# A change to a kernel

A Trainium2 kernel in raw Bass. Each change is traced through the code before it is run; then its result is given, and at the end why.

## The inputs

From the reference program:

~~~python
D_MODEL = 1024
BATCH = 1
SEQ = 256
DEPTH = 2
N_HEADS = 8
HEAD_DIM = 64
V_HEAD_DIM = 2 * HEAD_DIM
ATTN_QK_W = N_HEADS * 2 * HEAD_DIM
ATTN_V_W = N_HEADS * V_HEAD_DIM
Q_BLOCK = 128
CONV_W = 1024
CONV_K = 3
NUM_BUCKETS = 32
MAX_DISTANCE = 128
FF_DENSE = 2816
N_EXPERTS = 8
TOP_K = 2
FF_EXPERT = 3584
RMS_EPS = 1e-6
IN_W = 2 * ATTN_QK_W + ATTN_V_W + 3 * CONV_W + 2 * D_MODEL
N_DENSE_LAYERS = (DEPTH + 1) // 2
N_MOE_LAYERS = DEPTH // 2
kernel_name = "hybrid_diffattn_shortconv_moe_trunk"
_drawn_inputs = setup_inputs
def setup_inputs(seed: int = 0) -> dict:
    key = jax.random.key(seed)
    ks = jax.random.split(key, 17)
    f32 = jnp.float32
    nrm = lambda k, shape, s: (jax.random.normal(k, shape, f32) * s)
    x = jax.random.normal(ks[0], (BATCH, SEQ, D_MODEL), f32)
    rel_bias = nrm(ks[1], (NUM_BUCKETS, N_HEADS), 0.5)
    mix_norm_g = 1.0 + nrm(ks[2], (DEPTH, D_MODEL), 0.02)
    w_in = nrm(ks[3], (DEPTH, D_MODEL, IN_W), D_MODEL ** -0.5)
    lam_qk = nrm(ks[4], (DEPTH, 4, HEAD_DIM), 0.1)
    subln_g = 1.0 + nrm(ks[5], (DEPTH, V_HEAD_DIM), 0.02)
    conv_w = nrm(ks[6], (DEPTH, CONV_K, CONV_W), CONV_K ** -0.5)
    w_o_attn = nrm(ks[7], (DEPTH, ATTN_V_W, D_MODEL), ATTN_V_W ** -0.5)
    w_o_conv = nrm(ks[8], (DEPTH, CONV_W, D_MODEL), CONV_W ** -0.5)
    w_o = nrm(ks[9], (DEPTH, D_MODEL, D_MODEL), D_MODEL ** -0.5)
    ffn_norm_g = 1.0 + nrm(ks[10], (DEPTH, D_MODEL), 0.02)
    dense_w_gate_up = nrm(ks[11], (N_DENSE_LAYERS, D_MODEL, 2 * FF_DENSE), D_MODEL ** -0.5)
    dense_w_down = nrm(ks[12], (N_DENSE_LAYERS, FF_DENSE, D_MODEL), FF_DENSE ** -0.5)
    router_w = nrm(ks[13], (N_MOE_LAYERS, D_MODEL, N_EXPERTS), D_MODEL ** -0.5)
    expert_w_gate_up = nrm(ks[14], (N_MOE_LAYERS, N_EXPERTS, D_MODEL, 2 * FF_EXPERT), D_MODEL ** -0.5)
    expert_w_down = nrm(ks[15], (N_MOE_LAYERS, N_EXPERTS, FF_EXPERT, D_MODEL), FF_EXPERT ** -0.5)
    final_norm_g = 1.0 + nrm(ks[16], (D_MODEL,), 0.02)
    return {"x": x, "rel_bias": rel_bias, "mix_norm_g": mix_norm_g, "w_in": w_in,
            "lam_qk": lam_qk, "subln_g": subln_g, "conv_w": conv_w,
            "w_o_attn": w_o_attn, "w_o_conv": w_o_conv, "w_o": w_o,
            "ffn_norm_g": ffn_norm_g, "dense_w_gate_up": dense_w_gate_up,
            "dense_w_down": dense_w_down, "router_w": router_w,
            "expert_w_gate_up": expert_w_gate_up, "expert_w_down": expert_w_down,
            "final_norm_g": final_norm_g}
def setup_inputs(seed=0):
    import zlib
    import numpy as np
    out = dict(_drawn_inputs(seed))
    spreads = {}
    factors = {}
    for name, (base, spread) in spreads.items():
        noise = np.random.default_rng([zlib.crc32(name.encode()), seed]).standard_normal(out[name].shape)
        drawn = base * np.exp(spread * noise) if base else spread * noise
        out[name] = __import__('jax').numpy.asarray(drawn.astype(out[name].dtype))
    for name, factor in factors.items():
        out[name] = (out[name] * factor).astype(out[name].dtype)
    return out
~~~

## The kernel

This version passes the check below. Parts that the changes do not touch are left out, as marked.

~~~python
import math
from contextlib import ExitStack
import concourse.bass as bass
from concourse import mybir
P = 128
F32 = mybir.dt.float32
F32R = mybir.dt.float32r
I32 = mybir.dt.int32
ALU = mybir.AluOpType
ACT = mybir.ActivationFunctionType
AX = mybir.AxisListType.X
D = 1024
SEQ = 256
TT = SEQ // P
KC = D // P
HEADS = 8
HD = 64
NBUCKETS = 32
EPS = 1e-6
DEPTH = 2
FF = 2816
FE = 3584
EXPERTS = 8
CHUNK = 512
HALF = 2048
RAW = 6
SPLIT = 3
FFW = 256
FSTEPS = FF // FFW
MSTEPS = FE // CHUNK
SLOTS = 4
COLS = EXPERTS + SLOTS
# ... lines 33 to 38 stand in the diff
BLOCK_HALVES = 6 * MSTEPS
CYCLES = BLOCK_HALVES // RAW
MIX0 = (0, MIX_HALVES + DENSE_HALVES)
DENSE0 = MIX_HALVES
MOE0 = 2 * MIX_HALVES + DENSE_HALVES
UNIT = [("q", 0), ("k", 0), ("v", 0), ("q", 1), ("k", 1), ("v", 1), ("ch", 0), ("cc", 0), ("cb", 0),
        ("ch", 1), ("cc", 1), ("cb", 1), ("ga", 0), ("ga", 1), ("gc", 0), ("gc", 1),
        ("conv", 0), ("conv", 1), ("attn", 0), ("attn", 1), ("wo", 0), ("wo", 1)]
UNITS = len(UNIT)
W_IN_COL = {"q": 0, "k": D, "v": 2 * D, "ch": 3 * D, "cb": 4 * D, "cc": 5 * D, "ga": 6 * D, "gc": 7 * D}
S_CONV, S_ATTN, S_WO = (2 * UNIT.index((kind, 0)) for kind in ("conv", "attn", "wo"))
def unit_of(s):
    return (s // 2, s % 2) if s < S_WO else (UNITS - 2 + s % 2, (s - S_WO) // 2)
def last_half(u):
    return 2 * u + 1 if u < UNITS - 2 else MIX_HALVES - UNITS + u
def mixer_jobs():
    jobs = {s: [] for s in range(MIX_HALVES + 1)}
    for h in range(HEADS):
        a = 8 + 3 * h
        jobs[a].append(("scores", h))
        jobs[a + 2].append(("turn_w", h))
        jobs[a + 3].append(("values", h))
        jobs[a + 6].append(("turn_a", h))
    for s in jobs:
        jobs[s].sort(key=lambda j: ["scores", "turn_a", "values", "turn_w"].index(j[0]))
    for s, job in {2: ("turn_qk", 0), 4: ("turn_qk", 1), 9: ("turn_qk", 2), 10: ("turn_qk", 3),
                   16: ("turn_u", 0), 19: ("turn_b", 0), 22: ("turn_u", 1), 25: ("turn_b", 1),
                   38: ("turn_m", 0), 40: ("turn_m", 1)}.items():
        jobs[s].append(job)
    return jobs
JOBS = mixer_jobs()
JOB_BANKS = {"scores": (4, 5), "turn_w": (6,), "values": (7,), "turn_a": (6,),
             "turn_qk": (4, 5), "turn_u": (4, 5), "turn_b": (4, 5), "turn_m": (6, 7)}
# ... lines 72 to 84 left out
ACT_ROWS = {(layer, u): 2 * (6 * layer + i + 1) for layer in range(DEPTH) for i, u in enumerate(ROW_UNITS)}
# ... lines 86 to 90 left out
def build(nc, x, rel_bias, mix_norm_g, lam_qk, subln_g, conv_w, ffn_norm_g, router_w, final_norm_g,
          mix_slabs, dense_slabs, expert_slabs, bucket_of, out):
    lines = nc.dram_tensor("bias_lines", (HEADS, P, LINE), F32, kind="Internal").ap()
    with ExitStack() as ctx:
# ... lines 95 to 102 left out
        hT = sb("hT", [P, 2, KC * SEQ], F32R)
        aT_hi = sb("aT_hi", [P, KC * SEQ], F32R)
        aT_lo = sb("aT_lo", [P, KC * SEQ], F32R)
        cT_hi = sb("cT_hi", [P, KC * SEQ], F32R)
        cT_lo = sb("cT_lo", [P, KC * SEQ], F32R)
        rows = sb("rows", [P, TT * CHUNK])
        part = sb("part", [P, TT * CHUNK])
        prob = sb("prob", [P, 2, LINE])
        wgt = sb("wgt", [P, LINE])
        wgtT = sb("wgtT", [P, LINE])
        arow = sb("arow", [P, TT, P])
        squares = sb("squares", [P, TT, P])
        with ExitStack() as trunk:
            def shared(name, shape):
                return trunk.enter_context(nc.sbuf_tensor(name, shape, F32))
            q_buf = shared("q_buf", [P, KC * SEQ])
            k_buf = shared("k_buf", [P, KC * SEQ])
            v_buf = shared("v_buf", [P, KC * SEQ])
            bias = shared("bias", [P, HEADS, LINE])
            uT = shared("uT", [P, 4, SEQ + 2])
            yT = shared("yT", [P, KC * P])
# ... lines 124 to 127 left out
        before = sb("before", [P, P])
# ... lines 129 to 131 left out
        relb = sb("relb", [64, HEADS])
        gsub = sb("gsub", [P, DEPTH, P])
        conv_rows = sb("conv_rows", [DEPTH * 3 * KC, P])
        convT = sb("convT", [P, DEPTH, 3, KC])
        lam4 = sb("lam4", [P, 2, DEPTH])
        neg_lam = sb("neg_lam", [P, DEPTH])
# ... lines 138 to 146 left out
        rtr = sb("rtr", [P, KC * EXPERTS])
        rtr_parts = sb("rtr_parts", [P, KC, 2, EXPERTS], F32R)
# ... lines 149 to 151 left out
        earlier = sb("earlier", [P, EXPERTS, EXPERTS])
# ... lines 153 to 158 left out
        gap = sb("gap", [P, TT])
        places = sb("places", [P, 3, EXPERTS])
        key = sb("key", [P, EXPERTS])
        order_of = sb("order_of", [P, EXPERTS])
        narrow = sb("narrow", [P, EXPERTS])
        cap = sb("cap", [P, EXPERTS])
        over = sb("over", [P, EXPERTS])
        count_a = sb("count_a", [P, EXPERTS])
        count_b = sb("count_b", [P, EXPERTS])
        col_of = sb("col_of", [P, 2 * EXPERTS])
        within = sb("within", [P, TT, EXPERTS])
        gates = sb("gates", [P, TT, EXPERTS])
        src = sb("src", [P, 6, 2 * EXPERTS])
        seats = sb("seats", [P, 2 * TT + 1, COLS])
        seat = sb("seat", [P, 2 * TT + 1])
        ctl = sb("ctl", [P, 1 + COLS])
        ctl_i = sb("ctl_i", [P, 1 + COLS], I32)
        gate = sb("gate", [P, 1])
        bank = [ctx.enter_context(nc.psum_tensor(f"bank{b}", [P, CHUNK], F32)) for b in range(8)]
        def k_tok(buf):
            return buf[:, :].rearrange("p (k t) -> p k t", t=SEQ)
        def tok_d(buf):
            return buf[:, :].rearrange("p (t d) -> p t d", t=TT)
        def tok_c(buf):
            return buf[:, :].rearrange("p (t c) -> p t c", t=TT)
        def quad(ap):
            return ap.rearrange("p (c n) -> p c n", n=P)
        hT_hi, hT_lo = hT[:, 0, :], hT[:, 1, :]
        hrow, merged = tok_d(q_buf), tok_d(k_buf)
        qT, kT = k_tok(q_buf), k_tok(k_buf)
        v_rows, sig_conv = tok_d(v_buf), tok_d(k_buf)
        sig_attn = (tok_c(part), tok_c(rows))
# ... lines 191 to 197 stand in the diff
        ffT_hi, ffT_lo = cT_hi[:, 0:CHUNK], cT_lo[:, 0:CHUNK]
        y_hi, y_lo = cT_hi[:, CHUNK:CHUNK + D], cT_lo[:, CHUNK:CHUNK + D]
        pick_r = cT_hi[:, 1536:1792].rearrange("p (t j) -> p t j", t=TT)
        spread_r = cT_hi[:, 1792:2048].rearrange("p (t j) -> p t j", t=TT)
        pick = prob[:, 0, 0:256].rearrange("p (t j) -> p t j", t=TT)
        xg_hi, xg_lo = hT_hi[:, 0:D], hT_lo[:, 0:D]
        hr_hi, hr_lo = tok_d(aT_hi), tok_d(aT_lo)
        ff_hi, ff_lo = (ffT_hi, zero_r[:, :]), (ffT_lo, cT_lo[:, CHUNK + D:2 * CHUNK + D])
        ff_two = [hi.rearrange("p (j s) -> p j s", s=P) for hi in ff_hi]
        xg_two = xg_hi.rearrange("p (k s) -> p k s", s=P)
        xg_lo_k = xg_lo.rearrange("p (k s) -> p k s", s=P)
        gate_raw, up_raw = part[:, 0:CHUNK], part[:, CHUNK:2 * CHUNK]
        silu_T, prod_T = rows[:, 0:SEQ], rows[:, SEQ:2 * SEQ]
        upper, iota_x, fold = wgt[:, 0:P], wgt[:, P:2 * P], wgt[:, 2 * P:2 * P + NARROW]
        col_no = squares[:, :, :].rearrange("p t e -> p (t e)")[:, 0:COLS * 2 * EXPERTS].rearrange(
            "p (c e) -> p c e", c=COLS)
        wins, draws = beats[:, 0, :, :], ties[:, 0, :, :]
        terms = wgtT[:, 0:2 * COLS * 2 * EXPERTS].rearrange("p (r c e) -> p r c e", r=2, c=COLS)
        x_in = [sem(f"x_in{t}") for t in range(TT)]
        relb_in, bucket_in, lam_in, sub_in, conv_in, rtr_in, gain_in = (
            sem(n) for n in ("relb_in", "bucket_in", "lam_in", "sub_in", "conv_in", "rtr_in", "gain_in"))
        line_out, bias_in, out_sent = sem("line_out"), sem("bias_in"), sem("out_sent")
        landed = [sem(f"landed{i}") for i in range(RAW)]
        early_in = {MOE0 + i: sem(f"early_in{i}") for i in (3, 4)}
        hi_ready, lo_ready, half_used = sem("hi_ready"), sem("lo_ready"), sem("half_used")
        bank_full = {b: sem(f"bank_full{b}") for b in (4, 5, 6, 7)}
        const_ready = sem("const_ready")
        conv_ps, conv_sb = sem("conv_ps"), sem("conv_sb")
        sum_ps = sem("sum_ps")
        line_ps, line_sb, relb_ready = sem("line_ps"), sem("line_sb"), sem("relb_ready")
        gsub_ready, scaled = sem("gsub_ready"), sem("scaled")
        lam_sums, lam_exp = sem("lam_sums"), sem("lam_exp")
# ... lines 230 to 257 left out
        early_raw = {MOE0 + 3: v_buf[:, :], MOE0 + 4: bias_flat[:, 0:HALF]}
        moe_hi = {0: w_hi[:, 0, :], 1: w_hi[:, 1, :], 2: w_hi[:, 2, :], 3: e_k[:, :],
                  4: hT[:, :, KC * P:2 * KC * P], 5: e_q[:, :]}
# ... lines 261 to 272 left out
        def load_half(sp, n, src, cyc=0, slot_free=False):
# ... lines 274 to 280 left out
        def hi_slot_free(act, n, cyc, opening):
# ... lines 282 to 284 left out
            elif opening and n == MOE0 + 2:
                job_in_bank(act, DEPTH - 1, ("turn_m", 1), 7)
# ... lines 287 to 294 left out
        def split_hi(act, n, cyc=0):
# ... lines 296 to 301 left out
            if n >= MOE0 and n % RAW == 4:
                act.activation(hi_slot(n), in_pair(raw_of(n, early)),
                               ACT.Copy).then_inc(hi_ready, 1)
            else:
                act.activation(hi_slot(n), raw_of(n, early), ACT.Copy).then_inc(hi_ready, 1)
# ... lines 307 to 336 left out
        def job_out(eng, layer, job):
            kind, i = job
            head, both = HEADS * layer + i, 2 * layer + i
# ... lines 340 to 347 left out
            elif kind == "turn_qk":
                eng.wait_ge(qk_ready, 2 * (4 * layer + i) + 2)
            elif kind == "turn_u":
                eng.wait_ge(uT_ready, 2 * both + 2)
            elif kind == "turn_b":
                eng.wait_ge(c_ready, 2 * both + 2)
            else:
                eng.wait_ge(mT_lo_ready, 2 * both + 2)
        def job_in_bank(eng, layer, job, b):
            eng.wait_ge(bank_full[b], BANK_USES[b] * layer + BANK_AT[job, b])
        def rows_turned(eng, layer, s):
            past = [j for t in range(s) for j in JOBS[t] if j[0] in TURNS_OF_ROWS]
            if past:
                job_in_bank(eng, layer, past[-1], 5)
        def mixer_source(layer, s):
            return mix_slabs[layer, s]
        def bank_quads(b):
            return bank[b][:, :].rearrange("p (c n) -> p c n", n=P)
        block = ctx.enter_context(nc.Block())
        @block.sync
        def _(sp):
            for t in range(TT):
                sp.dma_start(X[:, t, :], x[0, P * t:P * t + P, :]).then_inc(x_in[t], 16)
            sp.dma_start(gain, mix_norm_g[0].partition_broadcast(P)).then_inc(gain_in, 16)
            load_half(sp, 0, mixer_source(0, 0))
            load_half(sp, 1, mixer_source(0, 1))
            sp.dma_start(relb[0:NBUCKETS, :], rel_bias).then_inc(relb_in, 16)
            sp.dma_start(bucket, bucket_of).then_inc(bucket_in, 16)
            sp.dma_start(conv_rows[:, :], conv_w.rearrange("l w (c p) -> (l w c) p", p=P)).then_inc(conv_in, 16)
            load_half(sp, 2, mixer_source(0, 2))
            sp.dma_start(lam_flat, lam_qk.rearrange("l i d -> (l i d)").partition_broadcast(P)).then_inc(lam_in, 16)
            sp.dma_start(gsub[:, :, :].rearrange("p l e -> p (l e)"),
# ... lines 380 to 386 stand in the diff
                                     ap=[[LINE - 1, P], [P * LINE, HEADS], [1, n]])).then_inc(bias_in, 16)
            for s in range(RAW + 2, MIX_HALVES):
                load_half(sp, s, mixer_source(0, s))
            n = DENSE0
            for hf in range(2):
                load_half(sp, n + hf, dense_slabs[hf])
            with sp.Fori(0, (FSTEPS - 1) // 2) as it:
                for i in range(2):
                    m = 2 * it + 1 + i
                    for hf in range(2):
                        load_half(sp, n + 2 + 3 * i + hf, one(dense_slabs, 3 * m + hf), it)
                    load_half(sp, n + 4 + 3 * i, one(dense_slabs, 3 * m - 1), it)
            load_half(sp, n + DENSE_HALVES - 1, dense_slabs[DENSE_HALVES - 1])
            for s in range(MIX_HALVES):
                load_half(sp, MIX0[1] + s, mixer_source(1, s))
            def stream_expert(e, b, opening=False):
                def gate_up(i, m):
                    return one(expert_slabs, BLOCK_HALVES * e + 6 * m + i)
                def down_rows(i, m):
                    return one(expert_slabs, BLOCK_HALVES * e + 6 * m + 4 + i)
                def load_step(m, cyc):
                    for i in range(4):
                        load_half(sp, MOE0 + 8 + i, gate_up(i, m), cyc)
                    for i in range(2):
                        load_half(sp, MOE0 + 12 + i, down_rows(i, m - 2), cyc)
                for i in range(3):
                    load_half(sp, MOE0 + i, gate_up(i, 0), CYCLES * b)
                if opening:
                    job_in_bank(sp, 1, ("values", HEADS - 1), 7)
                    load_early(sp, MOE0 + 3, gate_up(3, 0))
                    sp.wait_ge(biased, DEPTH * HEADS)
                    load_early(sp, MOE0 + 4, gate_up(0, 1))
# ... lines 419 to 446 left out
        def _(pool):
# ... lines 448 to 474 left out
            def head_norm(head):
# ... lines 476 to 487 left out
                for t in range(TT):
                    pool.wait_ge(scaled, 2 * head + t + 1)
                    pool.tensor_tensor(arow[:, t, :], arow[:, t, :], gsub[:, head // HEADS, :],
                                       ALU.mult).then_inc(arow_ready, 1)
            for layer in range(DEPTH):
                if layer == 0:
                    pool.wait_ge(gsub_ready, 1)
                for h in range(HEADS):
                    head_norm(HEADS * layer + h)
                norm_split(2 * layer + 1)
            job_in_bank(pool, DEPTH - 1, ("turn_w", HEADS - 1), 6)
# ... lines 499 to 509 left out
            theirs, own = key[:, :].unsqueeze(1).to_broadcast(square), key[:, :].unsqueeze(2).to_broadcast(square)
# ... lines 511 to 533 left out
            chain(pool.tensor_tensor(b[:, :], b[:, :], n_over.to_broadcast([P, EXPERTS]), ALU.mult))
            chain(pool.tensor_scalar(order_of[:, :], order_of[:, :], 2.0, None, ALU.mult))
            chain(pool.tensor_tensor(b[:, :], b[:, :], order_of[:, :], ALU.add))
            chain(pool.tensor_scalar(order_of[:, :], narrow[:, :], float(EXPERTS - 1), None, ALU.mult))
            chain(pool.tensor_tensor(col_of[:, 0:EXPERTS], b[:, :], order_of[:, :], ALU.subtract))
            chain(pool.tensor_tensor(col_no[:, :, :], col_no[:, :, :],
                                     col_of[:, :].unsqueeze(1).to_broadcast([P, COLS, 2 * EXPERTS]), ALU.subtract))
            chain(pool.tensor_scalar(col_no[:, :, :], col_no[:, :, :], 0.0, None, ALU.is_equal))
            pool.wait_ge(gates_ready, 1)
            chain(pool.tensor_scalar(src[:, 5, 0:EXPERTS], narrow[:, :], float(-NARROW), None, ALU.mult))
            for h in range(2):
                chain(pool.tensor_copy(src[:, 3:5, EXPERTS * h:EXPERTS * (h + 1)], gates[:, :, :]))
            each = [P, TT, EXPERTS]
            main, rest = src[:, 1:3, 0:EXPERTS], src[:, 1:3, EXPERTS:2 * EXPERTS]
            chain(pool.tensor_tensor(rest, places[:, 0:2, :], cap[:, :].unsqueeze(1).to_broadcast(each), ALU.subtract))
            chain(pool.tensor_scalar(within[:, :, :], rest, 0.0, None, ALU.is_lt))
            chain(pool.tensor_tensor(within[:, :, :], within[:, :, :], mask[:, :, :], ALU.mult))
            chain(pool.tensor_scalar(main, places[:, 0:2, :], 1.0, None, ALU.add))
            chain(pool.tensor_tensor(main, main, within[:, :, :], ALU.mult))
            chain(pool.tensor_tensor(within[:, :, :], mask[:, :, :], within[:, :, :], ALU.subtract))
            chain(pool.tensor_scalar(rest, rest, 1.0, None, ALU.add))
            chain(pool.tensor_tensor(rest, rest, within[:, :, :], ALU.mult))
            for r in (0, 2, 4):
                for c in range(COLS):
                    chain(pool.tensor_tensor(terms[:, :, c, :], src[:, r:r + 2, :],
                                             col_no[:, c:c + 1, :].to_broadcast([P, 2, 2 * EXPERTS]), ALU.mult))
                for n in (8, 4, 2, 1):
                    chain(pool.tensor_tensor(terms[:, :, :, 0:n], terms[:, :, :, 0:n], terms[:, :, :, n:2 * n], ALU.add))
                if r:
                    chain(pool.tensor_copy(seats[:, r - 1:r + 1, 1:COLS], terms[:, :, 1:COLS, 0]))
                else:
                    chain(pool.tensor_copy(ctl[:, 1:1 + COLS], terms[:, 0, :, 0]))
                    chain(pool.tensor_copy(seats[:, 0:1, 1:COLS], terms[:, 1:2, 1:COLS, 0]))
            pool.tensor_copy(ctl_i[:, :], ctl[:, :]).then_inc(route_ready, 1)
# ... lines 568 to 584 stand in the diff
                if q == 0:
                    act.wait_ge(x_in[t], 16)
                elif t == 0:
                    act.wait_ge(hrow_ready, 2 * q)
                if q:
                    act.wait_ge(x_new, X_ADDS[q] - 2 * (TT - 1 - t))
                if q or t:
                    act.wait_ge(ss_ready, 2 * q + t)
                act.activation(part[:, :], X[:, t, :], ACT.Square,
                               accum_out=ssq[:, t:t + 1]).then_inc(ss_ready, 1)
            def norm_hi(q, t):
                for g in range(2):
                    act.wait_ge(norm_ps, 4 * q + 2 * t + g + 1)
                    act.activation(k_tok(hT_hi)[:, 4 * g:4 * g + 4, P * t:P * t + P],
                                   bank_quads(NORM_BANK[q] + 2 * t + g), ACT.Copy).then_inc(hT_hi_ready, 1)
            def norm(q):
                if q == 2:
                    split_hi(act, NORM_AT[q] + 1)
                norm_sums(q, 0)
                if q == 0:
                    norm_sums(q, 1)
                    split_hi(act, 0)
                    norm_hi(q, 0)
                    split_hi(act, 1)
                elif q == 2:
                    norm_hi(q, 0)
                    norm_sums(q, 1)
                else:
                    split_hi(act, NORM_AT[q] + 1)
                    norm_hi(q, 0)
                    norm_sums(q, 1)
                norm_hi(q, 1)
            def next_gain(q, source):
# ... lines 618 to 620 left out
            def mixer(layer):
                n0 = MIX0[layer]
                for s in range(MIX_HALVES + 1):
                    if s < MIX_HALVES - 1:
                        split_hi(act, n0 + s + 2)
                    if s == 38 and layer == 1:
                        act.wait_ge(rtr_in, 16)
                        act.activation(rtr_parts[:, :, 0, :], rtr[:, :].rearrange("p (k e) -> p k e", e=EXPERTS),
                                       ACT.Copy).then_inc(rtr_hi_ready, 1)
# ... lines 630 to 637 left out
                    for kind, i in JOBS[s - 1] if s else []:
                        if kind == "scores":
                            act.wait_ge(biased, HEADS * layer + i + 1)
                            for t, c0, c1 in ((0, 0, P), (1, P, LINE)):
                                for m in range(2):
                                    act.activation(prob[:, m, c0:c1], prob[:, m, c0:c1], ACT.Exp,
                                                   bias=nmax[:, 2 * t + m:2 * t + m + 1],
                                                   accum_out=psum_row[:, 2 * t + m:2 * t + m + 1]).then_inc(exp_ready, 1)
                    for u in range(UNITS):
# ... lines 647 to 654 left out
                        if kind in ("q", "k", "cb"):
                            rows_turned(act, layer, s)
                            for t in range(TT):
                                act.activation(tok_c(rows)[:, t], banks[t][:, :], ACT.Copy,
                                               scale=HD ** -0.5 if kind == "q" else 1.0).then_inc(act_rows, 1)
                        if kind == "v":
                            for t in range(TT):
                                act.activation(v_rows[:, t, CHUNK * i:CHUNK * (i + 1)], banks[t][:, :],
                                               ACT.Copy).then_inc(v_ready, 1)
                        if kind == "ch":
                            for t in range(TT):
                                act.activation(tok_c(part)[:, t], banks[t][:, :], ACT.Copy).then_inc(ch_ready, 1)
# ... lines 667 to 671 left out
                        if kind == "gc":
                            if i == 0:
                                job_in_bank(act, layer, ("scores", HEADS - 1), 5)
# ... lines 675 to 677 left out
                    for kind, i in JOBS[s - 1] if s else []:
                        def full(b):
                            job_in_bank(act, layer, (kind, i), b)
                        if kind == "turn_w":
                            full(6)
                            if i or layer:
                                pl, ph = (layer, i - 1) if i else (layer - 1, HEADS - 1)
                                job_in_bank(act, pl, ("values", ph), 7)
                            act.activation(wgtT[:, :], bank[6][:, 0:LINE], ACT.Copy).then_inc(wgtT_ready, 1)
                        if kind == "values":
                            full(7)
                            if i or layer:
                                pl, ph = (layer, i - 1) if i else (layer - 1, HEADS - 1)
# ... lines 691 to 694 left out
                            act.activation(arow[:, :, :].rearrange("p t e -> p (t e)"), bank[7][:, 0:SEQ],
                                           ACT.Copy).then_inc(o_out, 1)
                        if kind == "turn_a":
                            full(6)
                            act.activation(k_tok(aT_hi)[:, i, :], bank[6][:, 0:SEQ], ACT.Copy).then_inc(aT_hi_ready, 1)
                        if kind == "turn_qk":
                            buf = kT if i % 2 else qT
                            for t in range(TT):
                                full(4 + t)
                                act.activation(buf[:, 4 * (i // 2):4 * (i // 2) + 4, P * t:P * t + P],
                                               bank_quads(4 + t), ACT.Copy).then_inc(qk_ready, 1)
                        if kind == "turn_u":
                            if i or layer:
                                act.wait_ge(yT_ready, 4 * (2 * layer + i))
                            for t in range(TT):
                                full(4 + t)
                                act.activation(uT[:, :, 2 + P * t:2 + P * t + P], bank_quads(4 + t),
                                               ACT.Copy).then_inc(uT_ready, 1)
# ... lines 713 to 715 left out
                            for c in range(4):
                                act.activation(yTv[:, c, :], uT[:, c, 2:2 + SEQ], ACT.Copy,
                                               scale=convT[:, layer, 2, 4 * i + c:4 * i + c + 1]).then_inc(tap_ready, 1)
                        if kind == "turn_b":
                            act.wait_ge(c_ready, 2 * (2 * layer + i) + 2)
                            act.activation(k_tok(cT_hi)[:, 4 * i:4 * i + 4, :], yTv, ACT.Copy).then_inc(cT_hi_ready, 1)
                        if kind == "turn_m":
                            for t in range(TT):
                                full(6 + t)
                                act.activation(k_tok(hT_hi)[:, 4 * i:4 * i + 4, P * t:P * t + P], bank_quads(6 + t),
                                               ACT.Copy).then_inc(mT_hi_ready, 1)
            def dense():
# ... lines 728 to 731 left out
                def turn_hi(m):
                    act.wait_ge(d_turn, m + 1)
                    act.activation(ffT_hi, bank[2][:, :], ACT.Copy).then_inc(d_hi, 1)
# ... lines 735 to 750 left out
            def experts():
                act.wait_ge(hrow_ready, 8)
                for t in range(TT):
                    act.activation(hr_hi[:, t, :], hrow[:, t, :], ACT.Copy).then_inc(hr_hi_ready, 1)
# ... lines 755 to 758 left out
                act.activation(places[:, :, :].rearrange("p a e -> p (a e)"), bank[5][:, 0:3 * EXPERTS],
                               ACT.Copy).then_inc(places_out, 1)
                split_hi(act, MOE0 + 3)
                def gathered(g, i, two=False):
                    act.wait_ge(gather_ps, 4 * g + i + 1)
                    b, lo = (6, 0) if i == 0 else (3, NARROW)
                    if two:
                        act.activation(xg_two[:, 0:4, lo:lo + NARROW], bank_quads(b)[:, :, lo:lo + NARROW],
                                       ACT.Copy).then_inc(xg_act, 1)
                    else:
                        act.activation((xg_hi if i == 0 else xg_lo)[:, 0:CHUNK], bank[b][:, :],
                                       ACT.Copy).then_inc(xg_act, 1)
                def take_y(b):
                    act.wait_ge(half_used, MOE0 + BLOCK_HALVES * b)
                    act.wait_ge(spread_ready, 2 * b)
                    for hf in range(2):
                        act.activation(y_hi[:, CHUNK * hf:CHUNK * (hf + 1)], bank[4 + hf][:, :], ACT.Copy,
# ... lines 776 to 780 left out
                def turn_hi(b, m, par):
                    act.wait_ge(e_turn, MSTEPS * b + m + 1)
                    act.activation(ff_hi[par], bank[2][:, :], ACT.Copy).then_inc(e_hi, 1)
                def take_gate(b, m, at):
# ... lines 785 to 787 left out
                    act.activation(gate_raw, bank[0][:, :], ACT.Copy).then_inc(e_silu, 1)
                def take_up(at):
                    act.wait_ge(half_used, at)
                    act.activation(up_raw, bank[1][:, :], ACT.Copy).then_inc(e_rows, 1)
# ... lines 792 to 794 left out
                def fold_hi(i2, m, par):
                    act.wait_ge(f_prod, MSTEPS * i2 + m + 1)
                    act.activation(ff_two[par][:, :, 0:NARROW], prod_T.rearrange("p (j s) -> p j s", s=NARROW),
                                   ACT.Copy).then_inc(e_hi, 1)
                def spread_out(b):
                    act.wait_ge(spread_ps, b + 1)
                    act.activation(spread_r, bank[7][:, 0:SEQ].rearrange("p (t j) -> p t j", t=TT),
                                   ACT.Copy).then_inc(spread_ready, 1)
                    act.activation(gate[:, :], bank[7][:, SEQ:SEQ + 1], ACT.Copy).then_inc(spread_ready, 1)
# ... lines 804 to 922 left out
        def _(dve):
# ... lines 924 to 975 left out
            def mixer(layer):
                n0 = MIX0[layer]
                for s in range(MIX_HALVES + 1):
# ... lines 979 to 985 left out
                    for kind, i in jobs:
                        if kind == "scores":
                            for m in range(2):
# ... lines 989 to 991 left out
                                chain(dve.tensor_tensor(prob[:, m, :], bank[4 + m][:, 0:LINE], bias[:, i, :],
                                                        ALU.add))
                            chain(dve.tensor_reduce(nmax[:, 0:2], prob[:, :, 0:P], AX, ALU.max, negate=True))
                            dve.tensor_reduce(nmax[:, 2:4], prob[:, :, P:LINE], AX, ALU.max,
# ... lines 996 to 1032 left out
                    for kind, i in jobs:
                        head = HEADS * layer + i
                        if kind == "scores":
# ... lines 1036 to 1039 left out
                            if head:
                                pl, ph = (layer, i - 1) if i else (layer - 1, HEADS - 1)
                                job_in_bank(dve, pl, ("turn_w", ph), 6)
                            for t, c0, c1 in ((0, 0, P), (1, P, LINE)):
# ... lines 1044 to 1047 left out
                            for t, c0, c1 in ((0, 0, P), (1, P, LINE)):
# ... lines 1049 to 1056 left out
                        if kind == "turn_u":
                            dve.wait_ge(uT_ready, 2 * (2 * layer + i) + 2)
                            dve.wait_ge(conv_sb, 1)
                            dve.wait_ge(tap_ready, 4 * (2 * layer + i) + 4)
                            for tap in (1, 0):
                                for c in range(4):
                                    w = convT[:, layer, tap, 4 * i + c:4 * i + c + 1]
# ... lines 1064 to 1111 left out
            def route():
# ... lines 1113 to 1118 left out
                row, col = logits[:, :, :].unsqueeze(2).to_broadcast(square), logits[:, :, :].unsqueeze(3).to_broadcast(square)
# ... lines 1120 to 1122 left out
                chain(dve.tensor_tensor(ties[:, :, :, :], ties[:, :, :, :],
                                        earlier[:, :, :].unsqueeze(1).to_broadcast(square), ALU.mult))
# ... lines 1125 to 1155 left out
                chain(dve.tensor_tensor(picked[:, :, :, :], chosen[:, :, :, :],
                                        top[:, :, :].unsqueeze(3).to_broadcast(both), ALU.mult))
# ... lines 1158 to 1163 left out
            def experts():
# ... lines 1165 to 1181 left out
                def gathered(g, i, two=False):
                    dve.wait_ge(gather_ps, 4 * g + i + 1)
                    b, lo = (7, 0) if i == 1 else (6, NARROW)
                    if two:
                        dve.tensor_copy(xg_two[:, 4:KC, lo:lo + NARROW],
# ... lines 1187 to 1309 left out
                for i in (4, 5):
                    split_lo(dve, MOE0 + i)
                wide_block(0, opening=True, next_narrow=True)
                dve.wait_ge(route_ready, 1)
                last = dve.value_load(ctl_i[0:1, 0:1], min_val=EXPERTS - 1, max_val=EXPERTS - 1 + SLOTS)
                with dve.Fori(0, 2) as i:
                    narrow_block(2 * i + 1, i)
                    wide_block(2 * i + 2, next_narrow=True)
                narrow_block(5, 2)
                with dve.Fori(6, last) as b:
                    wide_block(b)
                narrow_block(last, 3, closing=True)
                blocks = last + 1
                take_y(blocks)
                for i in range(4):
                    add_scattered(blocks, i)
            def constants():
                dve.wait_ge(lam_in, 16)
                for i in range(2):
                    chain(dve.tensor_tensor(lamq[:, :, 2 * i, :], lamq[:, :, 2 * i, :], lamq[:, :, 2 * i + 1, :], ALU.mult))
                    chain(dve.tensor_reduce(lam4[:, i, :], lamq[:, :, 2 * i, :], AX, ALU.add))
                dve.sem_inc(lam_sums, 1)
                dve.wait_ge(sub_in, 16)
                for l in range(DEPTH):
                    chain(dve.tensor_scalar(gsub[:, l, :], gsub[:, l, :], 1.0 - lambda_init(l), None, ALU.mult))
                dve.sem_inc(gsub_ready, 1)
            def lambdas():
                dve.wait_ge(lam_exp, 1)
                chain(dve.tensor_tensor(neg_lam[:, :], lam4[:, 1, :], lam4[:, 0, :], ALU.subtract))
                for l in range(DEPTH):
                    chain(dve.tensor_scalar(neg_lam[:, l:l + 1], neg_lam[:, l:l + 1], lambda_init(l), None, ALU.subtract))
            chain(dve.memset(zero_r[:, :].bitcast(F32), 0.0))
# ... lines 1342 to 1348 stand in the diff
            dve.sem_inc(d_lo, 1)
            dense()
            norm(2)
            mixer(1)
            norm(3)
            experts()
            dve.wait_ge(ss_ready, 2 * 4 + TT)
            y = rsqrt_of(ssq[:, 0:TT], 1.0 / D, slice(0, TT))
            dve.wait_ge(gain_in, 16 * 5)
            for t in range(TT):
                dve.scalar_tensor_tensor(out=hrow[:, t, :], in0=X[:, t, :], scalar=y[:, t:t + 1], in1=last_gain[:, :],
                                         op0=ALU.mult, op1=ALU.mult).then_inc(hrow_ready, 1)
        @block.tensor
        def _(pe):
            def bias_lines():
                n = DEPTH * 3 * KC
                pe.wait_ge(conv_in, 16)
# ... lines 1366 to 1378 stand in the diff
                    for c in range(4):
                        k = 4 * g + c
                        ins = pe.transpose(bank[NORM_BANK[q] + 2 * t + g][:, P * c:P * c + P], hrow[:, t, P * k:P * k + P], ident[:, :])
                    ins.then_inc(norm_ps, 1)
            def mixer(layer):
                n0 = MIX0[layer]
                def half(s, tiles, chunks=range(4)):
                    u, hf = unit_of(s)
                    hi, lo = {"conv": (k_tok(cT_hi), k_tok(cT_lo)),
                              "attn": (k_tok(aT_hi), k_tok(aT_lo))}.get(UNIT[u][0], (k_tok(hT_hi), k_tok(hT_lo)))
                    pe.wait_ge(lo_ready, n0 + s + 1)
                    for t in tiles:
                        for c in chunks:
                            k = 4 * hf + c
                            whi, wlo = half_parts(n0 + s, 4, c)
                            ins = product(pe, bank[2 * (u % 2) + t][:, :], hi[:, k, P * t:P * t + P],
                                          lo[:, k, P * t:P * t + P], whi, wlo, k == 0, k == KC - 1)
                    return ins
                norm_turn(2 * layer, 0)
                for s in range(MIX_HALVES):
                    u, hf = unit_of(s)
                    if hf == 0 and u >= 2:
                        unit_out(pe, layer, u - 2)
                    if s == S_CONV:
                        pe.wait_ge(cT_lo_ready, 2 * (layer + 1))
                    if s in (S_ATTN, S_ATTN + 1):
                        pe.wait_ge(aT_lo_ready, HEADS * layer + HEADS // 2 * (hf + 1))
                    if s in (S_WO, S_WO + 2):
                        pe.wait_ge(mT_lo_ready, 4 * layer + 2 * (hf + 1))
                    if s in (0, MIX_HALVES - 2):
                        continue
                    if s in (1, MIX_HALVES - 1):
                        for t in range(TT):
                            if s == 1:
                                pe.wait_ge(hT_lo_ready, 4 * 2 * layer + 2 * (t + 1))
                            half(s - 1, (t,))
                            if s == 1 and t == 0:
                                half(s, (t,), (0, 1))
                                norm_turn(2 * layer, 1)
                                ins = half(s, (t,), (2, 3))
                            else:
                                ins = half(s, (t,))
                            if s > 1 and t == 0:
                                ins.then_inc(sum_ps, 1)
                        ins.then_inc(half_used, 2)
                    else:
                        half(s, range(TT)).then_inc(half_used, 1)
                    if s == 1 and layer == 0:
                        bias_lines()
                    for job in JOBS[s]:
                        kind, i = job
                        for b in JOB_BANKS[kind]:
                            if JOB_BEFORE[job, b]:
                                job_out(pe, layer, JOB_BEFORE[job, b])
# ... lines 1433 to 1439 stand in the diff
                                pe.wait_ge(dve_rows, 2 * (2 * layer + i) + 2)
                            else:
                                source = ROW_UNITS[i if kind == "turn_qk" else 4 + i]
                                pe.wait_ge(act_rows, ACT_ROWS[layer, source])
                            for t in range(TT):
                                for c in range(4):
                                    ins = pe.transpose(bank[4 + t][:, P * c:P * c + P],
                                                       tok_c(rows)[:, t, P * c:P * c + P], ident[:, :])
                                ins.then_inc(bank_full[4 + t], 1)
                        if kind == "turn_m":
                            pe.wait_ge(merged_ready, 2 * (2 * layer + i) + 2)
                            for t in range(TT):
                                for c in range(4):
                                    k = 4 * i + c
                                    ins = pe.transpose(bank[6 + t][:, P * c:P * c + P],
                                                       merged[:, t, P * k:P * k + P], ident[:, :])
                                ins.then_inc(bank_full[6 + t], 1)
                        if kind == "scores":
                            pe.wait_ge(qk_ready, 8 * layer + (4 if i < 4 else 8))
                            for m in range(2):
                                r = slice(HD * m, HD * m + HD)
                                pe.matmul(bank[4 + m][:, 0:P], qT[r, i, 0:P], kT[r, i, 0:P], start=True, stop=True)
                                pe.matmul(bank[4 + m][:, P:LINE], qT[r, i, P:SEQ], kT[r, i, 0:SEQ],
                                          start=True, stop=True).then_inc(bank_full[4 + m], 1)
                        if kind == "turn_w":
                            pe.wait_ge(wgt_ready, 2 * head + 2)
                            for c in range(3):
                                ins = pe.transpose(bank[6][:, P * c:P * c + P], wgt[:, P * c:P * c + P], ident[:, :])
                            ins.then_inc(bank_full[6], 1)
                        if kind == "values":
                            pe.wait_ge(wgtT_ready, head + 1)
                            pe.wait_ge(v_ready, 4 * layer + (2 if i < 4 else 4))
# ... lines 1472 to 1474 left out
                            pe.matmul(bank[7][:, P:2 * P], wgtT[:, 2 * P:LINE], v_rows[:, 1, e], start=False,
# ... lines 1476 to 1481 left out
            def dense():
                n0 = DENSE0
                hi, lo = k_tok(hT_hi), k_tok(hT_lo)
                def tile_half(n, hf, t):
                    for c in range(4):
                        k = 4 * hf + c
                        whi, wlo = half_parts(n + hf, 4, c)
                        ins = product(pe, bank[t][:, :], hi[:, k, P * t:P * t + P],
                                      lo[:, k, P * t:P * t + P], whi, wlo, k == 0, k == KC - 1)
# ... lines 1491 to 1540 left out
            def experts():
                pe.wait_ge(rtr_lo_ready, 1)
                hi, lo = k_tok(hT_hi), k_tok(hT_lo)
                for t in range(TT):
                    norm_turn(3, t)
                    pe.wait_ge(hT_lo_ready, 12 + 2 * (t + 1))
                    for k in range(KC):
# ... lines 1548 to 1551 left out
                        ins = pe.matmul(bank[t][:, 0:EXPERTS], lo[:, k, at], rtr_parts[:, k, 0, :],
                                        start=False, stop=k == KC - 1, skip_group_check=True)
# ... lines 1554 to 1572 left out
                def up_half(n, cyc, b, hf, two=False):
                    pe.wait_ge(lo_ready, n + hf + 1 + RAW * cyc)
                    for c in range(4):
# ... lines 1576 to 1578 left out
                        if two:
                            ins = both_parts(bank[b][:, :], xg_two[:, k, :], whi, wlo, k == 0, k == KC - 1)
                        else:
                            ins = product(pe, bank[b][:, :], xg_hi[:, at], xg_lo[:, at], whi, wlo, k == 0, k == KC - 1)
# ... lines 1583 to 1706 left out
def bucket_lines():
    import numpy as np
    dist = SEQ - 1 - np.arange(LINE)
    exact = NBUCKETS // 2
    d = np.maximum(dist, 1).astype(np.float32)
    large = exact + (np.log(d / np.float32(exact)) / np.float32(math.log(128 / exact))
                     * np.float32(NBUCKETS - exact)).astype(np.int32)
    bucket = np.where(dist < exact, dist, np.minimum(large, NBUCKETS - 1))
    bucket = np.where(dist < 0, NBUCKETS, bucket)
    return (np.arange(NBUCKETS + 1)[:, None] == bucket[None, :]).astype(np.float32)
# ... lines 1717 to 1722 left out
    both = np.concatenate([w[:, c0:c0 + n], w[:, ff + c0:ff + c0 + n]], axis=1)
# ... lines 1724 to 1726 left out
def weight_slabs(w_in, w_o_attn, w_o_conv, w_o, dense_w_gate_up, dense_w_down, expert_w_gate_up, expert_w_down):
    import numpy as np
    mix = np.empty((DEPTH, MIX_HALVES, P, HALF), np.float32)
    for layer in range(DEPTH):
# ... lines 1731 to 1770 left out
~~~

## The check

Each version is built for the chip and then run in the instruction-level simulator with its race detector on. The run must end, and the outputs must be finite and agree with the reference within bounds. A version can fail by a data race, a semaphore race, a deadlock, NaN or inf, wrong values, a read of memory that it has not written, or a refusal by the build. The simulator fills memory that was never written with NaN and refuses most reads of bytes that still belong to an earlier tile.

## Change 1, to the kernel above

~~~diff
--- before.py
+++ after.py
@@ -33,6 +33,7 @@
 WIDE = EXPERTS // 2
 NARROW = P // 2
 LINE = 384
+COPIES = P // HEADS
 BIG = 1e30
 MIX_HALVES = 44
 DENSE_HALVES = 3 * FSTEPS
@@ -191,7 +192,7 @@
         bias_flat = bias[:, :, :].rearrange("p h j -> p (h j)")
         gain = yT[:, :]
         yTv = yT[:, :].rearrange("p (c t) -> p c t", t=SEQ)
-        relb_bc = v_buf[0:64, 0:HEADS * P].rearrange("b (h p) -> b h p", p=P)
+        relb_bc = v_buf[0:64, 0:P].rearrange("b (h r) -> b h r", r=COPIES)
         bucket = prob[0:NBUCKETS + 1, 0, :]
         lam_flat = k_buf[:, 0:DEPTH * 4 * HD]
         lamq = lam_flat.rearrange("p (l i d) -> p l i d", l=DEPTH, i=4)
@@ -380,7 +381,7 @@
                          subln_g.rearrange("l e -> (l e)").partition_broadcast(P)).then_inc(sub_in, 16)
             for s in range(3, RAW + 2):
                 load_half(sp, s, mixer_source(0, s))
-            sp.wait_ge(line_out, 16 * 2)
+            sp.wait_ge(line_out, 16)
             for c0, j0, n in ((0, SEQ - 1, P), (P, SEQ - 1 - P, 2 * P)):
                 sp.dma_start(bias[:, :, c0:c0 + n],
                              bass.AP(tensor=lines.tensor, offset=j0,
@@ -568,17 +569,14 @@
         @block.scalar
         def _(act):
             def bias_lines():
-                for h in range(HEADS):
-                    act.wait_ge(line_ps, h + 1)
-                    act.activation(bias[:, h, :], bank[4 + h % 4][:, 0:LINE], ACT.Copy).then_inc(line_sb, 1)
-                    if h == 0:
-                        act.wait_ge(conv_ps, 1)
-                        act.activation(convT[:, :, :, :].rearrange("p l w c -> p (l w c)"),
-                                       bank[4][:, LINE:LINE + DEPTH * 3 * KC], ACT.Copy).then_inc(conv_sb, 1)
-                    if h % 4 == 3:
-                        act.wait_ge(line_sb, h + 1)
-                        act.dma_start(lines[h - 3:h + 1].rearrange("h p j -> p h j"),
-                                      bias[:, h - 3:h + 1, :]).then_inc(line_out, 16)
+                act.wait_ge(conv_ps, 1)
+                act.activation(convT[:, :, :, :].rearrange("p l w c -> p (l w c)"),
+                               bank[4][:, LINE:LINE + DEPTH * 3 * KC], ACT.Copy).then_inc(conv_sb, 1)
+                act.wait_ge(line_ps, 1)
+                act.activation(bias[:, 0, :], bank[4][:, 0:LINE], ACT.Copy).then_inc(line_sb, 1)
+                act.wait_ge(line_sb, 1)
+                act.dma_start(lines.rearrange("h (r c) j -> (h r) c j", r=COPIES),
+                              bias[:, 0, :].unsqueeze(1).to_broadcast([P, P // COPIES, LINE])).then_inc(line_out, 16)
                 act.wait_ge(lam_sums, 1)
                 act.activation(lam4[:, :, :], lam4[:, :, :], ACT.Exp).then_inc(lam_exp, 1)
             def norm_sums(q, t):
@@ -1342,7 +1340,7 @@
             chain(dve.memset(relb[NBUCKETS:64, :], -BIG))
             norm(0)
             dve.wait_ge(relb_in, 16)
-            dve.tensor_copy(relb_bc, relb[:, :].unsqueeze(2).to_broadcast([64, HEADS, P])).then_inc(relb_ready, 1)
+            dve.tensor_copy(relb_bc, relb[:, :].unsqueeze(2).to_broadcast([64, HEADS, COPIES])).then_inc(relb_ready, 1)
             mixer(0)
             norm(1)
             dve.sem_inc(d_rows, 1)
@@ -1366,13 +1364,8 @@
                 pe.transpose(bank[4][:, LINE:LINE + n], conv_rows[:, :], ident[0:n, 0:n]).then_inc(conv_ps, 1)
                 pe.wait_ge(bucket_in, 16)
                 pe.wait_ge(relb_ready, 1)
-                for h in range(HEADS):
-                    if h >= 4:
-                        pe.wait_ge(line_sb, h - 3)
-                    if h == 4:
-                        pe.wait_ge(conv_sb, 1)
-                    pe.matmul(bank[4 + h % 4][:, 0:LINE], relb_bc[0:NBUCKETS + 1, h, :], bucket,
-                              start=True, stop=True).then_inc(line_ps, 1)
+                pe.matmul(bank[4][:, 0:LINE], v_buf[0:NBUCKETS + 1, 0:P], bucket,
+                          start=True, stop=True).then_inc(line_ps, 1)
             def norm_turn(q, t):
                 pe.wait_ge(hrow_ready, 2 * q + t + 1)
                 for g in range(2):
@@ -1433,7 +1426,8 @@
                             elif layer:
                                 job_out(pe, layer - 1, LAST_JOB[b])
                             else:
-                                pe.wait_ge(line_sb, HEADS)
+                                pe.wait_ge(conv_sb, 1)
+                                pe.wait_ge(line_sb, 1)
                         head = HEADS * layer + i
                         if kind in ("turn_qk", "turn_u", "turn_b"):
                             if kind == "turn_u":
~~~

### Trace

1. Hunks in the diff's order.
- `COPIES = P // HEADS` is added, value 16.
- `relb_bc` shrinks from `v_buf[0:64, 0:1024]` as [64, 8, 128] to `v_buf[0:64, 0:128]` as [64, 8, 16].
- The sync queue waits `line_out` at 16 instead of 32 before the `bias` loads from `lines`.
- Scalar `bias_lines`: eight line copies and two DMAs become one `convT` copy, one line copy into `bias[:, 0, :]` and one broadcasting DMA. The `conv_ps` part now stands before the `line_ps` part.
- Vector: the `relb_bc` copy is broadcast to [64, 8, 16].
- Tensor `bias_lines`: eight matmuls over banks 4 to 7 become one into `bank[4][:, 0:LINE]`. The in-loop waits on `line_sb` and `conv_sb` go.
- Tensor mixer: the first user of a bank waits `conv_sb` 1 and `line_sb` 1 instead of `line_sb` 8.

2. Stationary operand. The copy writes `v_buf[b, 16*h + r] = relb[b, h]` for 64 partitions and 128 columns. The matmul reads `v_buf[0:33, 0:128]`, all inside that write. `relb` rows 0 to 31 come from the DMA behind `relb_in` and rows 32 to 63 from the memset of -BIG. K is 33, M is 128 and N is 384, so the output is 1536 bytes per partition, within a 2 KiB bank. All operands are F32. Output partition 16*h + r holds the line of head h. For partition 0 that is h=0, for 17 it is h=1, for 127 it is h=7. The operand is legal and written.

3. Could `v_rows` overwrite those bytes while the matmul reads them? The Scalar engine writes `v_rows` when unit ("v", 0), halves 4 and 5, comes out. The Tensor engine runs `bias_lines()` directly after half 1 in its own order, and matmuls complete in program order, so the semaphore that reports half 5 follows the matmul. Closed on the Tensor order.

4. The DMA to DRAM. `lines` is [8, 128, 384]; the view `"h (r c) j -> (h r) c j"` with r=16 gives c=8. The r step is 8*384 = 3072 elements, and the h step is 128*384 = 49152 = 16*3072, so (h r) merges to one dimension of 128. The destination is [128, 8, 384]. The source is [128, 8, 384] with step 0 in the middle. Partition 16*h + r fills rows 8r to 8r+7 of head h: partition 0 fills head 0 rows 0 to 7, partition 17 fills head 1 rows 8 to 15, and partition 127 fills head 7 rows 120 to 127. Every row is named once. A source may repeat; a destination may not, and here it does not. The values equal the old ones.

5. Order around that DMA. `act.wait_ge(line_sb, 1)` holds it until the copy is complete. The one DMA adds 16, so `sp.wait_ge(line_out, 16)` is met only by its full completion. The later loads overwrite `bias[:, 0, ...]`, which this DMA reads, and the same wait covers that. There is one increment source and one threshold, so no semaphore race is visible here.

6. Bank 4 on entry. `norm_turn` uses banks from `NORM_BANK`, whose values are left out. In the s == 1 branch the Tensor engine waits `hT_lo_ready` for both t before half 1 ends, and `bias_lines()` comes after. The old code entered its transpose at the same point with the same guards, and that part is unaltered.

7. Inside bank 4. The Tensor order is now:
`pe.transpose(bank[4][:, LINE:LINE + n], ...).then_inc(conv_ps, 1)`,
`pe.wait_ge(bucket_in, 16)`,
`pe.wait_ge(relb_ready, 1)`,
`pe.matmul(bank[4][:, 0:LINE], ...).then_inc(line_ps, 1)`.
The Scalar order is:
`act.wait_ge(conv_ps, 1)`, a read of `bank[4][:, 384:432]`, `conv_sb` increment,
`act.wait_ge(line_ps, 1)`, a read of `bank[4][:, 0:384]`.
Question: can the Scalar read of columns 384 to 431 overlap the matmul write of columns 0 to 383? With `conv_ps` = 1 the Scalar read may start. With `relb_ready` = 1 and `bucket_in` = 16 the matmul may start. `relb_ready` comes from the Vector engine after `norm(0)`, and `bucket_in` comes from a DMA; neither depends on `conv_sb`. No Tensor wait on `conv_sb` stands between the transpose and the matmul, and the Scalar engine waits for `line_ps` only after its read. The pair is unordered.

8. Do disjoint columns make this harmless? The Trainium skill's PSUM page says the collision is per bank and 32-partition quadrant, with disjoint columns still colliding, and that the hardware neither stalls nor arbitrates. Columns 0 to 383 and 384 to 431 of 512 fp32 are one 2 KiB bank. The matmul writes partitions 0 to 127 and the `convT` read covers partitions 0 to 127, so all four quadrants are shared.

9. Did the removed lines order this pair? In the old Scalar loop at h=0, `act.wait_ge(line_ps, 1)` came first, so the first bank-4 matmul was complete before the `convT` read. The next bank-4 matmul was h=4, behind `if h == 4: pe.wait_ge(conv_sb, 1)`. That wait had no byte overlap to guard, only the shared bank. Both orderings are gone: the Scalar waits are swapped and the Tensor wait now sits after the matmul, at the first job.

10. Remaining places. The later Tensor users of banks 4 to 7 wait `conv_sb` 1 and `line_sb` 1, so both Scalar reads of bank 4 are complete before the next job writes it. Banks 5 to 7 no longer carry lines. The Vector `turn_u` taps still wait `conv_sb`. No circular wait appears: the Scalar engine needs `conv_ps` then `line_ps`, and the Tensor engine gives both without needing Scalar results in between.

11. Weighing. The values, shapes and DRAM layout come out right, and no hang is visible. One fault stands: the Scalar read of the transposed conv weights and the bias-line matmul touch bank 4 with no order between them, and if the Scalar engine is already waiting, they start at nearly the same moment. The forecast is a data race in the form of a PSUM bank conflict, met in `bias_lines` early in layer 0.

Verdict before the run: it fails with a data race (chance of passing: 10 in 100).

### Result

The version failed with a data race.

~~~text
PsumBankConflict: PSUM bank conflict (core 0): Activation READ(bank4) and the earlier PE WRITE(bank4) both use PSUM bank 4, partitions 0-31, and nothing orders them: the earlier instruction is PE instruction #66 and engine Activation is only synchronized with PE instructions through #65.
Prior Instruction I-6592 :  PE Matmult wait:S[relb_ready]>=1 out=[dt.float32@bank4_set:[[512, 128], [1, 384]]] in=[dt.float32@prob_set:[[768, 33], [1, 384]], dt.float32@v_buf_set:[[2048, 33], [1, 128]]] start_tensor_calc=True stop_tensor_calc=True tile_size=(64, 128) tile_position=(0, 0)  update:S[line_ps]++1
Current Instruction I-1556 : ACT Activation wait:S[conv_ps]>=1 out=[dt.float32@convT_set:[[48, 128], [1, 48]]] in=[dt.float32@bank4_set+384:[[512, 128], [1, 48]], 0, 1, 0] func=ActivationFunctionType.Copy  update:S[conv_sb]++1
~~~

## Trying a fix

Step 7 found it: PE instruction #66 is the matmul behind `relb_ready`, while the Activation read behind `conv_ps` knows PE only through #65, both on bank 4. The matmul must wait for `conv_sb`, restoring the order that the removed `h == 4` wait gave.

~~~diff
--- before.py
+++ after.py
@@ -1365,4 +1365,5 @@
                 pe.wait_ge(bucket_in, 16)
                 pe.wait_ge(relb_ready, 1)
+                pe.wait_ge(conv_sb, 1)
                 pe.matmul(bank[4][:, 0:LINE], v_buf[0:NBUCKETS + 1, 0:P], bucket,
                           start=True, stop=True).then_inc(line_ps, 1)
~~~

The matmul now starts only after the `convT` read of bank 4 has completed. The Scalar engine needs only `conv_ps` for that read, which the transpose has already given, so no cycle forms. The old code also waited here on Scalar results, so the Scalar engine reaches its half without later Tensor work. What remains is a fault hidden behind the first, perhaps in the broadcasting DMA; its layout and semaphores look right. Chance of passing: 90 in 100.

The patched version passed the check.

The pass confirms that the added `pe.wait_ge(conv_sb, 1)` orders the pair; the patched version was not run on a chip. The patch cures the fault and keeps the single matmul and the broadcast DMA. The overlap of the line matmul with the `convT` copy, which it rules out, was the fault itself. The later `pe.wait_ge(conv_sb, 1)` at a bank's first job becomes redundant. Putting the Scalar `line_ps` wait back ahead of the `convT` copy would be another place to mend.

## Why change 1 failed

The rule is the one on the Trainium skill's PSUM page: two engines must not use one PSUM bank and 32-partition quadrant at once, even at disjoint columns. Before the change, `act.wait_ge(line_ps, h + 1)` put the `h == 0` matmul before the read, and the `h == 4` wait put the next bank-4 matmul after it.

A chip would be exposed too: whenever the accesses overlap in time, the page gives `PSUM_COLLISION`, status 1004 and mostly wrong data in the reader.

The trace in hindsight. The forecast was right. Step 7 decided it by setting the two engines' orders side by side, step 8 supplied the bank and quadrant rule, and step 9 names both lost protections. Steps 7, 8 and 9 hold.

Step 3 rests partly on left-out lines, since the Scalar wait before the `v_rows` copy is not printed. Step 6 rests on the unprinted `NORM_BANK`, as it says.

The pass of the patched version, which keeps the broadcast DMA, the smaller `relb_bc` and the `line_out` threshold of 16, supports steps 2 to 5 in the simulator. The trace named no second fault, and none showed once the first was gone.

To carry over. When waits around a PSUM bank are moved or dropped, as when a loop of matmuls is folded into one, list every access to each bank by engine and check that each cross-engine pair that shares a 32-partition quadrant is ordered, even where the columns are disjoint.
